# A change to a kernel

A Trainium2 kernel in Tile. Each change is traced through the code before it is run; then its result is given, and at the end why.

## The inputs

From the reference program:

~~~python
D_MODEL = 1024
BATCH = 1
SEQ = 512
DEPTH = 2
CHUNK = 64
Q_BLOCK = 128
PLE_DIM = 256
RMS_EPS = 1e-6
SSM_GROUP_CH = 16
SSM_GROUPS = 16
SSM_WIDTH = SSM_GROUPS * SSM_GROUP_CH
SSM_STATE = 64
FOX_HEADS = 4
FOX_HEAD_DIM = 64
MLA_HEADS = 4
MLA_NOPE_DIM = 64
MLA_ROPE_DIM = 32
MLA_V_DIM = 64
MLA_Q_LORA = 192
MLA_KV_LORA = 128
ROPE_BASE = 10000.0
CHK_HEADS = 4
CHK_HEAD_DIM = 64
LEFT_CHUNKS = 8
REL_CLIP = 256
N_BRANCHES = 4
BRANCH_WIDTH = 256
IN_SIZES = (SSM_WIDTH,
            FOX_HEADS * FOX_HEAD_DIM, FOX_HEADS * FOX_HEAD_DIM, FOX_HEADS * FOX_HEAD_DIM, FOX_HEADS,
            MLA_Q_LORA, MLA_KV_LORA, MLA_ROPE_DIM,
            CHK_HEADS * CHK_HEAD_DIM, CHK_HEADS * CHK_HEAD_DIM, CHK_HEADS * CHK_HEAD_DIM)
D_IN = sum(IN_SIZES)
D_FF = 2816
N_EXPERTS = 8
TOP_K = 2
D_FF_EXPERT = 1408
MOE_BLOCK = 256
N_DENSE = (DEPTH + 1) // 2
N_MOE = DEPTH // 2
kernel_name = "hybrid_streaming_encoder_block"
~~~

The reference program's inputs, by name, type and shape:

~~~text
x: float32 [1, 512, 1024]
p: float32 [2, 1, 512, 256]
positions: int32 [1, 512]
w_in: float32 [2, 1024, 2148]
ssm_a_re: float32 [2, 16, 64]
ssm_a_im: float32 [2, 16, 64]
ssm_log_dt: float32 [2, 16]
ssm_b_re: float32 [2, 16, 64, 16]
ssm_b_im: float32 [2, 16, 64, 16]
ssm_c_re: float32 [2, 16, 16, 64]
ssm_c_im: float32 [2, 16, 16, 64]
ssm_d: float32 [2, 16, 16]
ssm_w_glu: float32 [2, 256, 256]
fox_b_f: float32 [2, 4]
mla_g_q: float32 [2, 192]
mla_w_uq: float32 [2, 192, 384]
mla_g_kv: float32 [2, 128]
mla_w_ukv: float32 [2, 128, 512]
chk_rel_bias: float32 [2, 4, 513]
w_branch: float32 [2, 4, 256, 1024]
w_gate: float32 [2, 4, 1024, 1024]
b_gate: float32 [2, 4, 1024]
w_o: float32 [2, 1024, 1024]
g_mix: float32 [2, 1024]
g_ffn: float32 [2, 1024]
ffn_w1: float32 [1, 1024, 2816]
ffn_w3: float32 [1, 1024, 2816]
ffn_w2: float32 [1, 2816, 1024]
moe_w_router: float32 [1, 1024, 8]
moe_b_router: float32 [1, 8]
moe_w1: float32 [1, 8, 1024, 1408]
moe_w3: float32 [1, 8, 1024, 1408]
moe_w2: float32 [1, 8, 1408, 1024]
g_ple: float32 [2, 1024]
ple_w_gate: float32 [2, 1024, 1024]
ple_w_up: float32 [2, 256, 1024]
g_final: float32 [1024]
~~~

## The kernel

This version passes the check below. Parts that the changes do not touch are left out, as marked.

~~~python
import math
from contextlib import ExitStack
import numpy as np
import concourse.bass as bass
import concourse.tile as tile
from concourse import mybir
from concourse._compat import with_exitstack
F = mybir.dt.float32
FR = mybir.dt.float32r
BF = mybir.dt.bfloat16
I32 = mybir.dt.int32
AF = mybir.ActivationFunctionType
OP = mybir.AluOpType
AX = mybir.AxisListType
PSUM = bass.MemoryType.PSUM
DRAM = bass.MemoryType.DRAM
D = 1024
S = 512
NT = 4
NK = 8
LAYERS = 2
FF = 2816
FE = 1408
NE = 8
EPS = 1e-6
NEG = -1.0e30
TWO_PI = 2.0 * math.pi
C1 = 6.28125
C2 = float(np.float32(np.floor((TWO_PI - C1) * 2.0 ** 19) / 2.0 ** 19))
# ... lines 30 to 37 stand in the diff
    act = nc.scalar.activation
    tt = nc.vector.tensor_tensor
    ts = nc.vector.tensor_scalar
    stt = nc.vector.scalar_tensor_tensor
    gts = nc.gpsimd.tensor_scalar
    gtt = nc.gpsimd.tensor_tensor
    mm = nc.tensor.matmul
    def new_pool(name, bufs=1, space=None, side="left"):
        if space is None:
            return tc.tile_pool(name=name, bufs=bufs, side=side, reuse_waits="tile")
        return tc.tile_pool(name=name, bufs=bufs, space=space)
    def pool(name, bufs, space=None):
        return ctx.enter_context(new_pool(name, bufs, space))
    const = pool("const", 1)
    stat = pool("stat", 1)
    wp = pool("wp", 4)
    tmp = pool("tmp", 2)
    small = pool("small", 2)
    pa = pool("pa", 4, PSUM)
    pb = pool("pb", 4, PSUM)
    dr = pool("dr", 1, DRAM)
    def bank_a():
        return pa.tile([128, 512], F, name="a", tag="a")
    def bank_b():
        return pb.tile([128, 512], F, name="b", tag="b")
    X = []
    for t in range(NT):
# ... lines 65 to 71 stand in the diff
    sgn = cst[:, 385:386]
    qa_a, qa_b = cst[:, 386:387], cst[:, 387:388]
    ka_a, ka_b = cst[:, 388:389], cst[:, 389:390]
    iota8 = cst[:, 392:400]
    rev8 = cst[:, 400:408]
# ... lines 77 to 82 stand in the diff
        raw = p.tile([128, slot], F, name="wraw", tag=tag + "raw", bufs=raw_bufs)
        hi = p.tile([128, slot], FR, name="whi", tag=tag + "hi", bufs=bufs)
        lo = p.tile([128, slot], FR, name="wlo", tag=tag + "lo", bufs=bufs)
        r = raw[:, :n]
        if len(src.shape) == 3:
            r = r.rearrange("p (a b) -> p a b", a=src.shape[1])
        nc.sync.dma_start(out=r, in_=src)
        act(hi[:, :n], raw[:, :n], AF.Copy)
        tt(out=lo[:, :n], in0=raw[:, :n], in1=hi[:, :n].bitcast(F), op=OP.subtract)
        h, l = hi[:, :n], lo[:, :n]
        if len(shape) == 3:
            h = h.rearrange("p (a b) -> p a b", a=shape[1])
            l = l.rearrange("p (a b) -> p a b", a=shape[1])
        if len(shape) == 4:
            h = h.rearrange("p (a b c) -> p a b c", a=shape[1], b=shape[2])
            l = l.rearrange("p (a b c) -> p a b c", a=shape[1], b=shape[2])
        return h, l
    def at(w, *i):
        return w[0][i], w[1][i]
    ALL = slice(None)
    def mm3(o, a, b, start, stop):
        mm(o, a[0], b[0], start=start, stop=False)
        mm(o, a[0], b[1], start=False, stop=False)
        mm(o, a[1], b[0], start=False, stop=stop)
    def split(ps, hi, lo, scale=None):
        if scale is None:
            act(hi, ps, AF.Copy)
            tt(out=lo, in0=ps, in1=hi.bitcast(F), op=OP.subtract)
        else:
            act(hi, ps, AF.Copy, scale=scale)
            stt(lo, ps, scale, hi.bitcast(F), op0=OP.mult, op1=OP.subtract)
# ... lines 114 to 118 left out
    def norm_rows(t, gb, xn):
        ss = small.tile([128, 1], F, name="ss", tag="ss", bufs=4)
        act(xn, X[t], AF.Square, accum_out=ss)
        r = rstd_of(ss, 1, D)
        stt(xn, X[t], r[:, 0:1], gb, op0=OP.mult, op1=OP.mult)
    def gain_rows(src, np_):
        gb = np_.tile([128, D], F, name="gb", tag="gb", bufs=1)
        nc.sync.dma_start(out=gb, in_=src.to_broadcast([128, D]))
        return gb
    def to_T(xn, t, hT):
        for h in range(2):
            ps = bank_b()
            for k in range(4):
                nc.tensor.transpose(ps[:, k * 128:(k + 1) * 128],
                                    xn[:, (4 * h + k) * 128:(4 * h + k + 1) * 128], ident)
            p3 = ps.rearrange("p (k q) -> p k q", k=4)
# ... lines 135 to 153 left out
        ts(n, n, MAGIC, None, op0=OP.subtract)
# ... lines 155 to 167 left out
    def setup():
# ... lines 169 to 188 left out
        with new_pool("sp", side="right") as sp:
# ... lines 190 to 193 left out
            def T(nm):
                return sp.tile(sh3, F, name=nm)
            dt, mag, th, sn, cs, t1, t2, den, nr = (T("s" + str(i)) for i in range(9))
# ... lines 197 to 231 left out
    def s5_prep(l, h):
        hs = slice(4 * h, 4 * h + 4)
        with new_pool("s5p", side="right") as p:
# ... lines 235 to 292 left out
            e1 = p.tile([128, 4, 64], F, name="e1", tag="bz")
# ... lines 294 to 398 left out
        ps = bank_a()
# ... lines 400 to 413 left out
    def rows_t(chunks, nper, width, hT, nk, consume, **kw):
        ws = [load(chunks(c), [128, min(nper, nk - c * nper), width], **kw) for c in range((nk + nper - 1) // nper)]
# ... lines 416 to 422 left out
    def residual(h):
        def f(t, ps):
            xs = X[t][:, h * 512:(h + 1) * 512]
            tt(out=xs, in0=xs, in1=ps, op=OP.add)
        return f
    def attention(ap, kind, qT, kT, V, vh, yps, a, T):
        for b in range(4):
# ... lines 430 to 438 left out
            src = s
            if kind == "chk":
                sb = ap.tile([128, S], F, name="sb", tag="sb", bufs=2)
                tt(out=sb[:, :n], in0=s[:, :n], in1=T[:, S - n:S], op=OP.add)
                src = sb
# ... lines 444 to 459 left out
    def mixer(l, first):
        with ExitStack() as mx_stack:
# ... lines 462 to 467 left out
            A = [ab.tile([128, S], F, name=f"A{m}") for m in range(NK)]
# ... lines 469 to 473 left out
            def gates(bi, dst):
                g = []
                for m in range(NK):
# ... lines 477 to 480 left out
                    t_ = dst(m)
# ... lines 482 to 484 left out
            def product(bi, yT, g, first):
                for m in range(NK):
                    if m % 4 == 0:
                        wb = load(I["w_branch"][l, bi, m // 4], [128, 2, 512])
# ... lines 489 to 574 left out
            def unit_chk(pr, V, yT):
# ... lines 576 to 584 left out
                for a in range(2):
                    h = 2 * pr + a
                    T = ap.tile([128, S], F, name="T", tag="T", bufs=2)
# ... lines 588 to 609 left out
            def unit_mla(pr, V, yT):
                qs = [qk_tile(f"mq{a}") for a in range(2)]
                ks = [qk_tile(f"mk{a}") for a in range(2)]
                sc = 96.0 ** -0.5
                for i in range(2):
                    ps = bank_a()
                    ws = slice((2 * i + pr) * 128, (2 * i + pr) * 128 + 128)
# ... lines 617 to 646 left out
            def ring(m):
# ... lines 648 to 677 left out
    def ffn(l):
        with new_pool("hp") as hp, ExitStack() as fs:
            hT = norm_T(I["g_ffn"][l:l + 1, :], hp)
            fp = fs.enter_context(new_pool("ffn"))
            for half in range(2):
                G = []
                for f in range(11):
                    fi = half * 11 + f
                    pss = []
                    for w_ in ("ffn_w1", "ffn_w3"):
# ... lines 688 to 693 left out
                        pss.append(ps)
                    t_ = fp.tile([128, S], F, name="t", tag="t", bufs=2)
                    act(t_, pss[0], AF.Silu)
                    tt(out=t_, in0=t_, in1=pss[1], op=OP.mult)
                    g = (fp.tile([128, S], FR, name="g_hi", bufs=12), fp.tile([128, S], FR, name="g_lo", bufs=12))
                    split(t_, g[0], g[1])
                    G.append(g)
                def dn(ps, f, t, w):
                    q = slice(t * 128, (t + 1) * 128)
                    mm3(ps, at(G[f], ALL, q), at(w, ALL, f % 2, ALL), start=(f == 0), stop=(f == 10))
                def src(h, f):
                    return I["ffn_w2"][half, h, :, f:f + min(2, 11 - f), :]
                for h in range(2):
                    if half == 0 or h == 0:
                        pss = [bank_b() for _ in range(NT)]
                        for f in range(11):
                            if f % 2 == 0:
                                w = load(src(h, f), [128, min(2, 11 - f), 512])
# ... lines 712 to 715 left out
                    else:
                        ws = [load(src(h, f), [128, min(2, 11 - f), 512], pool=fp, bufs=6) for f in range(0, 11, 2)]
                        for t in range(NT):
                            ps = bank_b()
                            for f in range(11):
                                dn(ps, f, t, ws[f // 2])
                            residual(h)(t, ps)
    def ple(l):
        with new_pool("hp") as hp, ExitStack() as fs:
            hT = norm_T(I["g_ple"][l:l + 1, :], hp)
            pp = fs.enter_context(new_pool("ple"))
            U = pp.tile([128, NT, D], F, name="U")
            pT = load(I["pT"][l], [128, 2, S])
            for h in range(2):
                w = load(I["ple_w_up"][l, h], [128, 2, 512])
                for t in range(NT):
                    q = slice(t * 128, (t + 1) * 128)
                    ps = bank_a()
                    for k in range(2):
                        mm3(ps, at(pT, ALL, k, q), at(w, ALL, k, ALL), start=(k == 0), stop=(k == 1))
                    act(U[:, t, h * 512:(h + 1) * 512], ps, AF.Copy, scale=0.5)
            def con(h):
                def f(t, ps):
                    t_ = pp.tile([128, S], F, name="t", tag="t", bufs=3)
                    act(t_, ps, AF.Tanh, scale=0.5)
                    stt(t_, t_, 1.0, U[:, t, h * 512:(h + 1) * 512], op0=OP.add, op1=OP.mult)
                    xs = X[t][:, h * 512:(h + 1) * 512]
                    tt(out=xs, in0=xs, in1=t_, op=OP.add)
# ... lines 744 to 760 stand in the diff
            return rt.tile([128, NT, NE], F, name=nm)
        def T2(nm):
            return rt.tile([128, NT], F, name=nm)
        def bt(a):
# ... lines 765 to 776 stand in the diff
            hT = norm_T(I["g_ffn"][l:l + 1, :], hp, rows_out=hd)
            w = load(I["moe_w_router"], [128, NK, NE])
            ps = bank_a()
            for k in range(NK):
                mm3(ps[0:8], at(w, ALL, k, ALL), at(hT, ALL, k, ALL), start=(k == 0), stop=(k == NK - 1))
        lgT = rt.tile([8, S], F, name="lgT")
        nc.vector.tensor_copy(lgT, ps[0:8])
        ps = bank_a()
        for t in range(NT):
# ... lines 786 to 792 stand in the diff
            fi = T2(f"fi{i}")
            nc.vector.tensor_reduce(out=m_, in_=L, axis=AX.X, op=OP.max)
            tt(out=o_, in0=L, in1=bt(m_), op=OP.is_equal)
            tt(out=o_, in0=o_, in1=be(rev8), op=OP.mult)
            nc.vector.tensor_reduce(out=fi, in_=o_, axis=AX.X, op=OP.max)
            tt(out=o_, in0=be(rev8), in1=bt(fi), op=OP.is_equal)
            if i == 0:
                stt(L, o_, -3.0e38, L, op0=OP.mult, op1=OP.add)
            oh.append(o_)
            mv.append(m_)
        sel = rt.tile([128, NT, NE], BF, name="sel")
        tt(out=sel, in0=oh[0], in1=oh[1], op=OP.add)
        ps = bank_b()
        for t in range(NT):
            o = ps[:, t * 8:(t + 1) * 8]
            for u in range(t):
                mm(o, onesm_b, sel[:, u, :], start=(u == 0), stop=False)
            mm(o, tri_b, sel[:, t, :], start=(t == 0), stop=True)
        for t in range(NT):
            mm(ps[:, 32:40], onesm_b, sel[:, t, :], start=(t == 0), stop=(t == NT - 1))
        pc = rt.tile([128, 40], F, name="pc")
# ... lines 814 to 875 stand in the diff
        ts(g1, g2, 1.0, None, op0=OP.add)
# ... lines 877 to 1012 stand in the diff
        stack.close()
    def dump(i):
        if dbg is not None:
            for t in range(NT):
                nc.sync.dma_start(out=dbg[i, t * 128:(t + 1) * 128, :], in_=X[t])
    def final():
        with new_pool("fin") as fp:
            gb = gain_rows(I["g_final"], fp)
            for t in range(NT):
                xn = fp.tile([128, D], F, name="xn", bufs=2)
                norm_rows(t, gb, xn)
                nc.sync.dma_start(out=out[t * 128:(t + 1) * 128, :], in_=xn)
    stop = I.get("_stop", 99)
    n = 0
    for l in range(LAYERS):
        for fn in ((lambda: mixer(l, l == 0)), (lambda: ffn(l) if l % 2 == 0 else moe(l // 2, l)), (lambda: ple(l))):
            if n >= stop:
                break
            fn()
            dump(n)
            n += 1
            if n == 1:
                clear_rows()
    final()
def layout(inp):
    f = {k: np.asarray(v) for k, v in inp.items()}
    L = LAYERS
    o = {}
    C = np.ascontiguousarray
    o["x"] = C(f["x"].reshape(S, D))
    o["pT"] = C(f["p"].reshape(L, S, 2, 128).transpose(0, 3, 2, 1)).reshape(L, 128, 1024)
    o["positions"] = C(f["positions"].reshape(1, S))
    w = f["w_in"]
    cols = [w[..., 0:256], w[..., 256:512], w[..., 512:768], w[..., 1380:1636], w[..., 1636:1892]]
    wt = np.concatenate(cols, axis=-1)
    o["w_in_T"] = C(wt.reshape(L, 8, 128, 10, 128).transpose(0, 3, 2, 1, 4)).reshape(L, 10, 128, 1024)
    tk = w[..., 1024:1380]
    o["w_in_tk"] = C(tk.reshape(L, 4, 2, 128, 356).transpose(0, 1, 3, 2, 4)).reshape(L, 4, 128, 712)
    vv = np.stack([w[..., 768:1024], w[..., 1892:2148]], axis=1)
    o["w_in_v"] = C(vv.reshape(L, 2, 2, 4, 128, 256).transpose(0, 1, 2, 4, 3, 5)).reshape(L, 2, 2, 128, 1024)
    def st(a):
        return a.reshape(L, 8, 2, 64)
    are = st(f["ssm_a_re"]).transpose(0, 2, 3, 1).reshape(L, 128, 8)
    aim = st(f["ssm_a_im"]).transpose(0, 2, 3, 1).reshape(L, 128, 8)
    ldt = st(np.repeat(f["ssm_log_dt"][:, :, None], 64, axis=2)).transpose(0, 2, 3, 1).reshape(L, 128, 8)
    o["ssm_par"] = C(np.stack([are, aim, ldt], axis=2))
    bz = np.zeros((L, 2, 64, 2, 8, 2, 16), np.float32)
    cz = np.zeros((L, 2, 64, 2, 8, 2, 16), np.float32)
    for c, (b, cc) in enumerate(((f["ssm_b_re"], f["ssm_c_re"]), (f["ssm_b_im"], f["ssm_c_im"]))):
        b = b.reshape(L, 8, 2, 64, 16)
        cc = cc.reshape(L, 8, 2, 16, 64)
# ... lines 1064 to 1066 left out
    o["ssm_b"] = C(bz.reshape(L, 128, 2, 8, 32))
    o["ssm_c"] = C(cz.reshape(L, 128, 2, 8, 32))
    d = f["ssm_d"].reshape(L, 8, 32).transpose(0, 2, 1)
    o["ssm_dz"] = C(np.tile(d, (1, 4, 1)))
    o["ssm_w_glu"] = f["ssm_w_glu"]
    o["fox_b_f"] = f["fox_b_f"]
    o["mla_g"] = C(np.concatenate([f["mla_g_q"], f["mla_g_kv"]], axis=1))
    uq = f["mla_w_uq"].reshape(L, 192, 4, 96)
    nope = uq[..., :64]
    pe = uq[..., 64:]
    sw = np.concatenate([pe[..., 16:], pe[..., :16]], axis=-1)
    parts = [nope[:, :, 0:2].reshape(L, 192, 128), nope[:, :, 2:4].reshape(L, 192, 128)]
    for pr in range(2):
        a = pe[:, :, 2 * pr:2 * pr + 2].reshape(L, 192, 64)
        b = sw[:, :, 2 * pr:2 * pr + 2].reshape(L, 192, 64)
        parts.append(np.concatenate([a, b], axis=-1))
    uq = np.concatenate(parts, axis=-1)
    uqp = np.zeros((L, 256, 512), np.float32)
    uqp[:, :192] = uq
    o["mla_w_uq"] = C(uqp.reshape(L, 2, 128, 512).transpose(0, 2, 1, 3))
    ukv = f["mla_w_ukv"].reshape(L, 128, 4, 128)
    o["mla_w_ukv"] = C(np.concatenate([ukv[..., :64].reshape(L, 128, 256), ukv[..., 64:].reshape(L, 128, 256)], axis=-1))
    p_ = np.arange(128)[:, None]
    j_ = np.arange(512)[None, :]
    idx = np.clip(p_ + 384 - j_, -256, 256) + 256
    o["chk_T"] = C(f["chk_rel_bias"][:, :, idx])
    o["w_gate"] = C(f["w_gate"].reshape(L, 4, 8, 128, 8, 128).transpose(0, 1, 4, 3, 2, 5)).reshape(L, 4, 8, 128, 1024)
    o["b_gate"] = C(f["b_gate"].reshape(L, 4, 8, 128).transpose(0, 3, 1, 2))
    o["w_branch"] = C(f["w_branch"].reshape(L, 4, 2, 128, 2, 512).transpose(0, 1, 4, 3, 2, 5)).reshape(L, 4, 2, 128, 1024)
    def rows(a):
        return C(a.reshape(L, 4, 2, 128, 2, 512).transpose(0, 4, 1, 3, 2, 5)).reshape(L, 2, 4, 128, 1024)
    o["w_o"] = rows(f["w_o"])
    o["ple_w_gate"] = rows(f["ple_w_gate"])
    o["ple_w_up"] = C(f["ple_w_up"].reshape(L, 2, 128, 2, 512).transpose(0, 3, 2, 1, 4)).reshape(L, 2, 128, 1024)
    for nm in ("ffn_w1", "ffn_w3"):
        o[nm] = C(f[nm][0].reshape(8, 128, 22, 128).transpose(2, 1, 0, 3)).reshape(22, 128, 1024)
    o["ffn_w2"] = C(f["ffn_w2"][0].reshape(2, 11, 128, 2, 512).transpose(0, 3, 2, 1, 4))
# ... lines 1104 to 1118 stand in the diff
    c[:, 256:384] = (i[:, None] < i[None, :])
    c[:, 384] = INV_FREQ[(i % 32) % 16]
    c[:, 385] = np.where((i % 32) < 16, -1.0, 1.0)
    even = (i % 32) == 0
    c[:, 386], c[:, 387] = ~even, even
    c[:, 388], c[:, 389] = -even.astype(np.float32), ~even
    c[:, 392:400] = np.arange(8)
    c[:, 400:408] = 8 - np.arange(8)
    c[:, 408:412] = i[:, None] + 128 * np.arange(4)
# ... lines 1128 to 1133 stand in the diff
def kernel(**inputs):
    import concourse.bacc as _bacc
    from concourse.bass_utils import run_bass_kernel_spmd as _run
    nc = _bacc.Bacc("TRN2", target_bir_lowering=False, num_devices=1)
    arrays, aps = {}, {}
    for name, a in layout(inputs).items():
        a = np.ascontiguousarray(a)
        arrays[f"in_{name}"] = a
        aps[name] = nc.dram_tensor(f"in_{name}", a.shape, mybir.dt.from_np(a.dtype), kind="ExternalInput").ap()
    out = nc.dram_tensor("out_0", (S, D), F, kind="ExternalOutput").ap()
    with tile.TileContext(nc) as tc:
        trunk(tc, aps, out)
    r = _run(nc, [arrays], core_ids=[0])
    return np.asarray(r.results[0]["out_0"]).reshape(1, S, D)
~~~

## The check

Each version is built for the chip and then run in the instruction-level simulator with its race detector on. The run must end, and the outputs must be finite and agree with the reference within bounds. A version can fail by a data race, a semaphore race, a deadlock, NaN or inf, wrong values, a read of memory that it has not written, or a refusal by the build. The simulator fills memory that was never written with NaN and refuses most reads of bytes that still belong to an earlier tile. Tile gives a tile its slot at its first write; tiles of one tag take their slots in the order in which the code first writes them, while other ready work may be reordered; a deadlock over slots is found when the kernel is built. The race detector takes semaphore waits and drains, with what follows from them, as order. Queue order serves between TensorE's matmuls and transposes, except in the row-tile case below; on another engine it does not order a compute instruction's write after an earlier compute instruction's read, whatever the distance. It also counts as data races, when nothing orders them, two engines on one PSUM bank and 32-partition quadrant, reads included; two matmuls from different row tiles of one tiling mode into one bank and quadrant; and two Pool instructions in which different Q7 cores both read or both write the same 16 partitions, the cores being counted from each operand's start partition. A wait on an engine's compute instruction covers its earlier compute instructions. Most reads of SBUF or PSUM bytes last written under another tensor's name are refused, padding included.

## Change 1, to the kernel above

~~~diff
--- before.py
+++ after.py
@@ -30,8 +30,9 @@
 C3 = TWO_PI - C1 - C2
 MAGIC = 12582912.0
 PI_LO = 3.1415925
-FCH = [(0, 384), (384, 384), (768, 384), (1152, 256)]
-NI = 20
+FCH = [(0, 512), (512, 512), (1024, 384)]
+NX = 6
+NR = NE * 192 + NX * 128
 @with_exitstack
 def trunk(ctx, tc, I, out, dbg=None):
     nc = tc.nc
@@ -65,7 +66,7 @@
         x_t = stat.tile([128, D], F, name=f"x{t}")
         nc.sync.dma_start(out=x_t, in_=I["x"][t * 128:(t + 1) * 128, :])
         X.append(x_t)
-    cst = const.tile([128, 528], F, name="cst")
+    cst = const.tile([128, 720], F, name="cst")
     nc.sync.dma_start(out=cst, in_=I["consts"])
     ident = cst[:, 0:128]
     invf = cst[:, 384:385]
@@ -77,6 +78,7 @@
     tokid = cst[:, 408:412]
     ones8 = cst[:, 428:436]
     mhalf = cst[:, 492:500]
+    iota192 = cst[:, 528:720]
     def load(src, shape, pool=None, bufs=None, raw_bufs=2, slot=1024, tag="w"):
         n = int(np.prod(shape[1:]))
         p = wp if pool is None else pool
@@ -744,17 +746,17 @@
                 return f
             rows_k(lambda c: I["ple_w_gate"][l, 0, c], 2, 512, hT, NK, con(0))
             rows_t(lambda c: I["ple_w_gate"][l, 1, c], 2, 512, hT, NK, con(1), pool=pp, bufs=4)
-    yd = dr.tile([NI * 128, D], F, name="yd")
+    yd = dr.tile([NR, D], F, name="yd")
     def clear_rows():
         with new_pool("zr", side="right") as zp:
             z = zp.tile([128, D], F, name="z0")
             nc.gpsimd.memset(z, 0.0)
-            for i in range(8, NI):
-                nc.gpsimd.dma_start(out=yd[i * 128:(i + 1) * 128, :], in_=z)
+            for r in range(NE * 128, NR, 128):
+                nc.sync.dma_start(out=yd[r:r + 128, :], in_=z)
     def moe(j, l):
         hd = dr.tile([S, D], F, name="hd")
-        tb = dr.tile([128 * NI, 1], I32, name="tb")
-        ie_d = dr.tile([1, 4], I32, name="ie_d")
+        tb = dr.tile([NR, 1], I32, name="tb")
+        ie_d = dr.tile([1, 8], I32, name="ie_d")
         stack = ExitStack()
         rt = stack.enter_context(new_pool("rt"))
         def T3(nm):
@@ -765,12 +767,14 @@
             return a.unsqueeze(2).to_broadcast([128, NT, NE])
         def be(a):
             return a.unsqueeze(1).to_broadcast([128, NT, NE])
-        zero = rt.tile([128, NI], I32, name="zero")
+        zero = rt.tile([128, NR // 128], I32, name="zero")
         nc.gpsimd.memset(zero, 0)
-        tb2 = tb.rearrange("(p i) o -> p (i o)", p=128)
-        nc.sync.dma_start(out=tb2, in_=zero)
+        nc.sync.dma_start(out=tb.rearrange("(p i) o -> p (i o)", p=128), in_=zero)
         tok_i = rt.tile([128, NT], I32, name="tok_i")
         nc.vector.tensor_copy(tok_i, tokid)
+        tk2 = rt.tile([128, NT, 2], BF, name="tk2")
+        nc.vector.tensor_copy(tk2[:, :, 0], tokid[:, 0:1].to_broadcast([128, NT]))
+        tt(out=tk2[:, :, 1], in0=tokid, in1=tokid[:, 0:1].to_broadcast([128, NT]), op=OP.subtract)
         rb = rt.tile([128, NE], F, name="rb")
         nc.sync.dma_start(out=rb, in_=I["moe_b_router"][j:j + 1, :].to_broadcast([128, NE]))
         with new_pool("hp") as hp:
@@ -786,7 +790,7 @@
             nc.tensor.transpose(ps[:, t * 8:(t + 1) * 8], lgT[:, t * 128:(t + 1) * 128], ident[0:8, 0:8])
         L = T3("L")
         tt(out=L, in0=ps[:, 0:32].rearrange("p (t e) -> p t e", t=NT), in1=be(rb), op=OP.add)
-        oh, mv, w3 = [], [], T3("w3")
+        oh, mv = [], []
         for i in range(2):
             m_ = T2(f"m{i}")
             o_ = T3(f"oh{i}")
@@ -814,62 +818,255 @@
         nc.vector.tensor_copy(pc, ps[:, 0:40])
         pos = pc[:, 0:32].rearrange("p (t e) -> p t e", t=NT)
         cnt = pc[:, 32:40]
+        ief = rt.tile([1, 16], F, name="ief")
+        iei = rt.tile([1, 16], I32, name="iei")
+        nc.vector.tensor_copy(iei[:, 0:8], cnt[0:1])
+        posm = T3("posm")
+        stt(posm, sel, -4096.0, pos, op0=OP.mult, op1=OP.add)
+        TI = rt.tile([128, NE, 2], I32, name="TI")
+        def token_ids(es):
+            ps = bank_b()
+            for e in es:
+                oh_e = rt.tile([128, NT, 192], BF, name="oh_e", tag="oh_e", bufs=2)
+                for t in range(NT):
+                    ts(oh_e[:, t, :], iota192, posm[:, t, e:e + 1], None, op0=OP.is_equal)
+                for b, (c0, c1) in enumerate(((0, 128), (128, 192))):
+                    for t in range(NT):
+                        mm(ps[0:c1 - c0, e * 4 + 2 * b:e * 4 + 2 * b + 2], oh_e[:, t, c0:c1], tk2[:, t, :],
+                           start=(t == 0), stop=(t == NT - 1))
+            e0, e1 = es[0], es[-1] + 1
+            for b, n in enumerate((128, 64)):
+                p4 = ps[0:n, e0 * 4:e1 * 4].rearrange("p (e b c) -> p e b c", b=2, c=2)
+                tif = rt.tile([128, NE], F, name="tif", tag="tif", bufs=2)
+                nc.vector.tensor_reduce(out=tif[0:n, e0:e1], in_=p4[:, :, b, :], axis=AX.X, op=OP.add)
+                nc.vector.tensor_copy(TI[0:n, e0:e1, b], tif[0:n, e0:e1])
+        p = stack.enter_context(new_pool("moe"))
+        def gather(n, idx, tag):
+            xg = p.tile([n, D], F, name=tag, tag=tag)
+            nc.gpsimd.indirect_dma_start(out=xg, out_offset=None, in_=hd,
+                                         in_offset=bass.IndirectOffsetOnAxis(ap=idx, axis=0))
+            return xg
+        def gathers(e):
+            if e < NE:
+                XG[e] = gather(128, TI[:, e, 0:1], "xa"), gather(64, TI[0:64, e, 1:2], "xb")
+        def pair(shape, nm):
+            return p.tile(shape, FR, name=nm + "_hi"), p.tile(shape, FR, name=nm + "_lo")
+        XG = {}
+        NRING, NRAW = 12, 4
+        ring = [(wp.tile([128, 1024], FR, name="whi", tag="whi"), wp.tile([128, 1024], FR, name="wlo", tag="wlo"))
+                for _ in range(4)]
+        ring += [pair([128, 1024], f"r{i}") for i in range(NRING - 4)]
+        raws = [wp.tile([128, 1024], F, name="wraw", tag="wraw", bufs=2) for _ in range(2)]
+        raws += [p.tile([128, 1024], F, name=f"raw{i}") for i in range(NRAW - 2)]
+        pa_ = [bank_a() for _ in range(4)]
+        pd = [bank_b() for _ in range(2)]
+        pdb, pub = bank_b(), bank_b()
+        heA = [pair([128, NK, 128], f"heA{i}") for i in range(2)]
+        heB = [pair([128, NK, 64], f"heB{i}") for i in range(2)]
+        tA = [p.tile([128, 512], F, name=f"tA{i}") for i in range(2)]
+        tB = [p.tile([128, 512], F, name=f"tB{i}") for i in range(2)]
+        gA = [pair([128, 4, 128], f"gA{i}") for i in range(2)]
+        gB = [pair([128, 4, 64], f"gB{i}") for i in range(2)]
+        SEQ = []
+        for i in (0, 1, 0, 2, 1, 2):
+            up_ = not (i in [x[1] for x in SEQ])
+            if up_:
+                SEQ += [("u", i, k) for k in range(NK)]
+            else:
+                SEQ += [("d", i, f) for f in range(FCH[i][1] // 128)]
+        NP = len(SEQ)
+        def weights(n, er=None):
+            kind, i, k = SEQ[n % NP]
+            e = n // NP
+            if kind == "u":
+                a = (I["moe_w13a"], i) if i < 2 else (I["moe_w13b"], 0)
+                src = a[0][e, a[1], k] if er is None else a[0][bass.ds(er, 1), a[1], k].rearrange("o p f -> p (o f)")
+                w = 2 * FCH[i][1]
+            else:
+                f = FCH[i][0] + k * 128
+                src = I["moe_w2"][e, f:f + 128, :] if er is None else \
+                    I["moe_w2"][bass.ds(er, 1), f:f + 128, :].rearrange("o p f -> p (o f)")
+                w = 1024
+            raw, (hi, lo) = raws[n % NRAW], ring[n % NRING]
+            nc.sync.dma_start(out=raw[:, :w], in_=src)
+            act(hi[:, :w], raw[:, :w], AF.Copy)
+            tt(out=lo[:, :w], in0=raw[:, :w], in1=hi[:, :w].bitcast(F), op=OP.subtract)
+        def rows_T(xg, he, banks):
+            n = xg.shape[0]
+            per = 512 // n
+            for h in range(NK // per):
+                for k in range(per):
+                    nc.tensor.transpose(banks[h][:, k * n:(k + 1) * n],
+                                        xg[:, (per * h + k) * 128:(per * h + k + 1) * 128], ident[0:n, 0:n])
+                p3 = banks[h].rearrange("p (k q) -> p k q", k=per)
+                split(p3, he[0][:, per * h:per * h + per, :], he[1][:, per * h:per * h + per, :])
+        def tokens(e):
+            if e < NE:
+                rows_T(XG[e][0], heA[e % 2], (pa_[2], pa_[3]))
+                rows_T(XG[e][1], heB[e % 2], (pa_[1],))
+        def piece(n, b, he):
+            kind, i, k = SEQ[n % NP]
+            hi, lo = ring[n % NRING]
+            fw = FCH[i][1]
+            if kind == "u":
+                w = [(hi[:, x * fw:(x + 1) * fw], lo[:, x * fw:(x + 1) * fw]) for x in range(2)]
+                st = (he[0][:, k, :], he[1][:, k, :])
+                dst = (pa_[2 * (i % 2)][:, :fw], pa_[2 * (i % 2) + 1][:, :fw]) if b == 0 else \
+                    (pub[0:64, :fw], pub[64:128, :fw])
+                first, last = k == 0, k == NK - 1
+            else:
+                w = [(hi[:, x * 512:(x + 1) * 512], lo[:, x * 512:(x + 1) * 512]) for x in range(2)]
+                g = (gA, gB)[b][i % 2]
+                st = (g[0][:, k, :], g[1][:, k, :])
+                dst = (pd[0], pd[1]) if b == 0 else (pdb[0:64], pdb[64:128])
+                first, last = i == 0 and k == 0, i == 2 and k == fw // 128 - 1
+            for q, (sa, sb) in enumerate(((0, 0), (0, 1), (1, 0))):
+                for x in range(2):
+                    mm(dst[x], st[sa], w[x][sb], start=first and q == 0, stop=last and q == 2)
+        def evac(i, b):
+            fw = FCH[i][1]
+            if b == 0:
+                act(tA[i % 2][:, :fw], pa_[2 * (i % 2)][:, :fw], AF.Silu)
+                tt(out=tA[i % 2][:, :fw], in0=tA[i % 2][:, :fw], in1=pa_[2 * (i % 2) + 1][:, :fw], op=OP.mult)
+            else:
+                act(tB[i % 2][64:128, :fw], pub[0:64, :fw], AF.Silu)
+                tt(out=tB[i % 2][0:64, :fw], in0=tB[i % 2][64:128, :fw], in1=pub[64:128, :fw], op=OP.mult)
+        def turn(i, b):
+            nb = FCH[i][1] // 128
+            n, t_, bank, g = ((128, tA, pa_[2 * (i % 2)], gA), (64, tB, pub, gB))[b]
+            g = g[i % 2]
+            for f in range(nb):
+                nc.tensor.transpose(bank[:, f * n:(f + 1) * n], t_[i % 2][0:n, f * 128:(f + 1) * 128], ident[0:n, 0:n])
+            split(bank[:, :nb * n].rearrange("p (k q) -> p k q", k=nb), g[0][:, 0:nb, :], g[1][:, 0:nb, :])
+        def put(rows, b):
+            if b == 0:
+                ye = p.tile([128, D], F, name="ye")
+                act(ye[:, 0:512], pd[0], AF.Copy)
+                nc.vector.tensor_copy(ye[:, 512:1024], pd[1])
+                nc.sync.dma_start(out=rows, in_=ye)
+            else:
+                yb = p.tile([128, 512], F, name="yb")
+                act(yb, pdb, AF.Copy)
+                for h in range(2):
+                    nc.sync.dma_start(out=rows[:, h * 512:(h + 1) * 512], in_=yb[64 * h:64 * h + 64])
+        def expert(e, both, he=None, hb=None, total=NE * NP, base=None, er=None):
+            base = e * NP if base is None else base
+            state = {"b": 0, "n": 0}
+            tasks = []
+            def done():
+                while state["n"] < (min(state["a"], state["b"]) if both else state["a"]):
+                    n = base + state["n"] + NRING
+                    if n < total:
+                        weights(n, er)
+                    state["n"] += 1
+            state["a"] = 0
+            def A(j):
+                piece(base + j, 0, he)
+                state["a"] = j + 1
+                if SEQ[j][0] == "u" and SEQ[j][2] == NK - 1:
+                    evac(SEQ[j][1], 0)
+                done()
+            def B(j):
+                if not both:
+                    return
+                piece(base + j, 1, hb)
+                state["b"] = j + 1
+                if SEQ[j][0] == "u" and SEQ[j][2] == NK - 1:
+                    evac(SEQ[j][1], 1)
+                done()
+            def T(i, b):
+                if b == 0 or both:
+                    turn(i, b)
+            for j in range(8):
+                A(j)
+                if j >= 2:
+                    B(j - 2)
+            B(6)
+            B(7)
+            for j in range(8):
+                A(8 + j)
+                if j == 1:
+                    T(0, 0)
+                if j == 2:
+                    T(0, 1)
+                if j >= 4:
+                    B(8 + j - 4)
+            for j in range(4, 8):
+                B(8 + j)
+            for j in range(4):
+                A(16 + j)
+                B(16 + j)
+                if j == 1:
+                    T(1, 0)
+                    T(1, 1)
+            for j in range(8):
+                A(20 + j)
+                if j >= 2:
+                    B(20 + j - 2)
+            B(26)
+            B(27)
+            for j in range(4):
+                A(28 + j)
+                B(28 + j)
+                if j == 1:
+                    T(2, 0)
+                    T(2, 1)
+                if j == 2 and er is None:
+                    tokens(e + 1)
+            for j in range(3):
+                A(32 + j)
+            for j in range(3):
+                B(32 + j)
+            if both:
+                put(yd[NE * 128 + e * 64:NE * 128 + e * 64 + 64, :], 1)
+        for t_ in pa_ + pd + [pdb, pub]:
+            nc.vector.memset(t_[:, 0:1], 0.0)
+        for t_ in tA + tB:
+            nc.gpsimd.memset(t_[:, 0:1], 0.0)
+        for pr_ in heA + heB + gA + gB:
+            for t_ in pr_:
+                nc.gpsimd.memset(t_[:, 0, 0:1].bitcast(F), 0.0)
+        token_ids([0])
+        gathers(0)
+        for n in range(NRING):
+            weights(n)
+        token_ids(list(range(1, NE)))
+        cv = [nc.values_load(iei[:, e:e + 1], min_val=0, max_val=S) for e in range(NE)]
+        tokens(0)
         nx = rt.tile([128, NE], F, name="nx")
         inc = rt.tile([128, NE], F, name="inc")
-        base = rt.tile([128, NE], F, name="base")
-        ts(nx, cnt, 256.0, None, op0=OP.is_gt)
-        stt(nx, cnt, 384.0, nx, op0=OP.is_gt, op1=OP.add)
+        ts(nx, cnt, 192.0, None, op0=OP.is_gt)
+        stt(nx, cnt, 320.0, nx, op0=OP.is_gt, op1=OP.add)
+        stt(nx, cnt, 448.0, nx, op0=OP.is_gt, op1=OP.add)
         nc.vector.tensor_tensor_scan(out=inc, data0=ones8, data1=nx, initial=0.0, op0=OP.mult, op1=OP.add)
-        tt(out=base, in0=inc, in1=nx, op=OP.subtract)
-        qd, q2, item, rem, w1_ = T3("qd"), T3("q2"), T3("item"), T3("rem"), T3("w1_")
-        bi = rt.tile([128, NE], F, name="bi")
-        stt(bi, base, 7.0, iota8, op0=OP.add, op1=OP.subtract)
-        ts(q2, pos, 256.0, None, op0=OP.is_ge)
-        ts(qd, pos, 128.0, None, op0=OP.is_ge)
-        ts(item, qd, 8.0, None, op0=OP.mult)
-        tt(out=w1_, in0=q2, in1=be(bi), op=OP.mult)
-        tt(out=item, in0=item, in1=w1_, op=OP.add)
-        tt(out=item, in0=item, in1=be(iota8), op=OP.add)
-        stt(w1_, pos, 384.0, q2, op0=OP.is_ge, op1=OP.add)
-        tt(out=qd, in0=qd, in1=w1_, op=OP.add)
-        stt(w1_, w1_, 1.0, q2, op0=OP.mult, op1=OP.mult)
-        tt(out=item, in0=item, in1=w1_, op=OP.add)
-        stt(rem, qd, -128.0, pos, op0=OP.mult, op1=OP.add)
-        stt(w1_, rem, float(NI), item, op0=OP.mult, op1=OP.add)
-        addr = rt.tile([128, 2, NT], I32, name="addr")
+        c2 = rt.tile([128, NE], F, name="c2")
+        tt(out=c2, in0=inc, in1=nx, op=OP.subtract)
+        stt(c2, c2, 2.0, iota8, op0=OP.mult, op1=OP.subtract)
+        ts(c2, c2, 7.0, 64.0, op0=OP.add, op1=OP.mult)
+        c1 = rt.tile([128, NE], F, name="c1")
+        ts(c1, iota8, -64.0, 896.0, op0=OP.mult, op1=OP.add)
+        w1_, w3 = T3("w1_"), T3("w3")
+        stt(w3, be(iota8), 128.0, pos, op0=OP.mult, op1=OP.add)
+        stt(w1_, pos, 128.0, be(c1), op0=OP.is_ge, op1=OP.mult)
+        tt(out=w3, in0=w3, in1=w1_, op=OP.add)
+        stt(w1_, pos, 192.0, be(c2), op0=OP.is_ge, op1=OP.mult)
+        tt(out=w3, in0=w3, in1=w1_, op=OP.add)
         slot = rt.tile([128, 2, NT], I32, name="slot")
-        def pick(src, dst, nm):
-            for i in range(2):
-                pk = T3(f"pk{nm}{i}")
-                tt(out=pk, in0=src, in1=oh[i], op=OP.mult)
-                fi = T2(f"pf{nm}{i}")
-                nc.vector.tensor_reduce(out=fi, in_=pk, axis=AX.X, op=OP.add)
-                nc.vector.tensor_copy(dst[:, i, :], fi)
-        pick(w1_, addr, "a")
-        scs = []
         for i in range(2):
-            for t in range(NT):
-                sc = nc.gpsimd.indirect_dma_start(
-                    out=tb, out_offset=bass.IndirectOffsetOnAxis(ap=addr[:, i, t:t + 1], axis=0),
-                    in_=tok_i[:, t:t + 1], in_offset=None)
-                for o in scs:
-                    tc.declare_no_dep(sc.ins, o.ins, reason="slots are distinct")
-                scs.append(sc)
-        TI = rt.tile([128, NI], I32, name="TI")
-        nc.sync.dma_start(out=TI, in_=tb2)
-        ief = rt.tile([1, 16], F, name="ief")
-        nc.vector.tensor_copy(ief[:, 0:8], cnt[0:1])
-        ie = rt.tile([1, 4, NE], F, name="ie")
-        tt(out=ie, in0=inc[0:1].unsqueeze(1).to_broadcast([1, 4, NE]),
-           in1=iota8[0:1, 0:4].unsqueeze(2).to_broadcast([1, 4, NE]), op=OP.is_le)
-        nc.vector.tensor_reduce(out=ief[:, 8:12], in_=ie, axis=AX.X, op=OP.add)
-        ts(ief[:, 8:12], ief[:, 8:12], 7.0, None, op0=OP.min)
-        nc.vector.tensor_copy(ief[:, 12:13], inc[0:1, 7:8])
-        iei = rt.tile([1, 16], I32, name="iei")
-        nc.vector.tensor_copy(iei[:, 0:13], ief[:, 0:13])
-        nc.sync.dma_start(out=ie_d, in_=iei[:, 8:12])
-        stt(w3, item, 128.0, rem, op0=OP.mult, op1=OP.add)
-        pick(w3, slot, "s")
+            pk = T3(f"pk{i}")
+            tt(out=pk, in0=w3, in1=oh[i], op=OP.mult)
+            fi = T2(f"pf{i}")
+            nc.vector.tensor_reduce(out=fi, in_=pk, axis=AX.X, op=OP.add)
+            nc.vector.tensor_copy(slot[:, i, :], fi)
+        ie = rt.tile([1, 8, NE], F, name="ie")
+        tt(out=ie, in0=inc[0:1].unsqueeze(1).to_broadcast([1, 8, NE]),
+           in1=iota8[0:1].unsqueeze(2).to_broadcast([1, 8, NE]), op=OP.is_le)
+        nc.vector.tensor_reduce(out=ief[:, 0:8], in_=ie, axis=AX.X, op=OP.add)
+        ts(ief[:, 0:8], ief[:, 0:8], 7.0, None, op0=OP.min)
+        nc.vector.tensor_copy(ief[:, 8:9], inc[0:1, 7:8])
+        iex = rt.tile([1, 16], I32, name="iex")
+        nc.vector.tensor_copy(iex[:, 0:9], ief[:, 0:9])
+        nc.sync.dma_start(out=ie_d, in_=iex[:, 0:8])
         g1, g2 = T2("g1"), T2("g2")
         tt(out=g2, in0=mv[1], in1=mv[0], op=OP.subtract)
         act(g2, g2, AF.Exp)
@@ -877,136 +1074,37 @@
         nc.vector.reciprocal(g1, g1)
         tt(out=g2, in0=g2, in1=g1, op=OP.mult)
         gate = (g1, g2)
-        p = stack.enter_context(new_pool("moe"))
-        def gather(idx):
-            xg = p.tile([128, D], F, name="xg", bufs=2)
-            nc.gpsimd.indirect_dma_start(out=xg, out_offset=None, in_=hd,
-                                         in_offset=bass.IndirectOffsetOnAxis(ap=idx, axis=0))
-            return xg
-        def rows_T(xg, b):
-            he = (p.tile([128, NK, 128], FR, name=f"he_hi{b}", bufs=2 - b),
-                  p.tile([128, NK, 128], FR, name=f"he_lo{b}", bufs=2 - b))
-            for h in range(2):
-                ps = bank_a()
-                for k in range(4):
-                    nc.tensor.transpose(ps[:, k * 128:(k + 1) * 128],
-                                        xg[:, (4 * h + k) * 128:(4 * h + k + 1) * 128], ident)
-                p3 = ps.rearrange("p (k q) -> p k q", k=4)
-                split(p3, he[0][:, 4 * h:4 * h + 4, :], he[1][:, 4 * h:4 * h + 4, :])
-            return he
-        def load13(src, fw):
-            return load(src, [128, 2, 2, fw], pool=p, bufs=6, raw_bufs=2, slot=1536, tag="x")
-        def up(he, ws, fw, b):
-            ps1, ps3 = bank_a(), bank_a()
-            for c in range(4):
-                for a in range(2):
-                    k = 2 * c + a
-                    for x_, ps in enumerate((ps1, ps3)):
-                        mm3(ps[:, :fw], at(he, ALL, k, ALL), at(ws[c], ALL, a, x_, ALL),
-                            start=(k == 0), stop=(k == NK - 1))
-            t_ = p.tile([128, 384], F, name="t", tag=f"t{b}", bufs=2)
-            act(t_[:, :fw], ps1[:, :fw], AF.Silu)
-            tt(out=t_[:, :fw], in0=t_[:, :fw], in1=ps3[:, :fw], op=OP.mult)
-            return t_
-        def turn(t_, fw, b):
-            nb = fw // 128
-            ps = bank_a()
-            for i in range(nb):
-                nc.tensor.transpose(ps[:, i * 128:(i + 1) * 128], t_[:, i * 128:(i + 1) * 128], ident)
-            g = (p.tile([128, 3, 128], FR, name=f"ge_hi{b}", bufs=2 - b), p.tile([128, 3, 128], FR, name=f"ge_lo{b}", bufs=2 - b))
-            split(ps[:, :fw].rearrange("p (k q) -> p k q", k=nb), g[0][:, 0:nb, :], g[1][:, 0:nb, :])
-            return g
-        def down(py, g, ws, i):
-            nb = FCH[i][1] // 128
-            for f in range(nb):
-                for h in range(2):
-                    mm3(py[h], at(g, ALL, f, ALL), at(ws[f], ALL, slice(h * 512, (h + 1) * 512)),
-                        start=(i == 0 and f == 0), stop=(i == 3 and f == nb - 1))
-        def put(py, rows):
-            ye = p.tile([128, D], F, name="ye", bufs=1)
-            act(ye[:, 0:512], py[0], AF.Copy)
-            nc.vector.tensor_copy(ye[:, 512:1024], py[1])
-            nc.sync.dma_start(out=rows, in_=ye)
-        def src13(e, i, c):
-            return I["moe_w13a"][e, i, c] if i < 3 else I["moe_w13b"][e, c]
-        def load2(e, i):
-            f0, fw = FCH[i]
-            return [load(I["moe_w2"][e, f * 128:(f + 1) * 128, :], [128, D]) for f in range(f0 // 128, (f0 + fw) // 128)]
-        steps = [(e, i) for e in range(NE) for i in range(4)]
-        W13, W2, HE, TT, PY, CV, XG = {}, {}, {}, {}, {}, {}, {}
-        def prefetch(s, c):
-            if s < len(steps):
-                e, i = steps[s]
-                W13.setdefault(s, []).append(load13(src13(e, i, c), FCH[i][1]))
-        def tokens(e):
-            if e < NE:
-                xs = [gather(TI[:, e + 8 * b:e + 8 * b + 1]) for b in range(2)]
-                HE[e, 0] = rows_T(xs[0], 0)
-                XG[e] = xs[1]
-        tokens(0)
-        for c in range(2):
-            prefetch(0, c)
-        def back(s, b):
-            e, i = steps[s]
-            g = turn(TT[s, b], FCH[i][1], b)
-            down(PY[e, b], g, W2[s], i)
-            if i == 3:
-                put(PY[e, b], yd[(e + 8 * b) * 128:(e + 8 * b + 1) * 128, :])
-        for s in range(len(steps) + 1):
-            if s < len(steps):
-                e, i = steps[s]
-                fw = FCH[i][1]
-                for c in range(2, 4):
-                    prefetch(s, c)
-                if i == 0:
-                    PY[e, 0] = [bank_b() for _ in range(2)]
-                    HE[e, 1] = rows_T(XG[e], 1)
-                    CV[e] = nc.values_load(iei[:, e:e + 1], min_val=0, max_val=S)
-            if s > 0:
-                W2[s - 1] = load2(*steps[s - 1])
-                back(s - 1, 0)
-            if s < len(steps):
-                TT[s, 0] = up(HE[e, 0], W13[s], fw, 0)
-            for c in range(2):
-                prefetch(s + 1, c)
-            if s > 0 and (s == len(steps) or i == 0):
-                with tc.If(CV[steps[s - 1][0]] > 128):
-                    back(s - 1, 1)
-            if s < len(steps):
-                if i == 0:
-                    PY[e, 1] = [bank_b() for _ in range(2)]
-                with tc.If(CV[e] > 128):
-                    if i > 0:
-                        back(s - 1, 1)
-                    TT[s, 1] = up(HE[e, 1], W13[s], fw, 1)
-                if i == 2:
-                    tokens(e + 1)
-        nex = nc.values_load(iei[:, 12:13], min_val=0, max_val=4)
+        scs = []
+        for i in range(2):
+            for t in range(NT):
+                sc = nc.gpsimd.indirect_dma_start(
+                    out=tb, out_offset=bass.IndirectOffsetOnAxis(ap=slot[:, i, t:t + 1], axis=0),
+                    in_=tok_i[:, t:t + 1], in_offset=None)
+                for o in scs:
+                    tc.declare_no_dep(sc.ins, o.ins, reason="slots are distinct")
+                scs.append(sc)
+        for e in range(NE):
+            gathers(e + 1)
+            with tc.If(cv[e] > 128) as c:
+                expert(e, True, heA[e % 2], heB[e % 2])
+            with c.Else():
+                expert(e, False, heA[e % 2])
+            put(yd[e * 128:(e + 1) * 128, :], 0)
+        nex = nc.values_load(iex[:, 8:9], min_val=0, max_val=NX)
         with tc.For_i(0, nex, 1) as it:
             e1 = p.tile([1, 1], I32, name="e1")
             nc.sync.dma_start(out=e1, in_=ie_d[:, bass.ds(it, 1)])
             er = nc.values_load(e1, engines=[mybir.EngineType.SP], min_val=0, max_val=7)
             ti = p.tile([128, 1], I32, name="ti")
-            nc.sync.dma_start(out=ti, in_=tb2[:, bass.ds(it + 16, 1)])
-            he = rows_T(gather(ti[:, 0:1]), 1)
-            py = [bank_b() for _ in range(2)]
-            for i, (f0, fw) in enumerate(FCH):
-                ws = []
-                for c in range(4):
-                    if i < 3:
-                        a = I["moe_w13a"][bass.ds(er, 1), i, c]
-                    else:
-                        a = I["moe_w13b"][bass.ds(er, 1), c]
-                    ws.append(load13(a.rearrange("o p f -> p (o f)"), fw))
-                t_ = up(he, ws, fw, 1)
-                w2 = [load(I["moe_w2"][bass.ds(er, 1), f * 128:(f + 1) * 128, :].rearrange("o p f -> p (o f)"), [128, D])
-                      for f in range(f0 // 128, (f0 + fw) // 128)]
-                g = turn(t_, fw, 1)
-                down(py, g, w2, i)
-            put(py, yd[bass.ds(it * 128 + 2048, 128), :])
+            nc.sync.dma_start(out=ti, in_=tb[bass.ds(it * 128 + NE * 192, 128), :])
+            rows_T(gather(128, ti[:, 0:1], "xa"), heA[0], (pa_[2], pa_[3]))
+            for n in range(NRING):
+                weights(n, er)
+            expert(0, False, heA[0], total=NP, er=er)
+            put(yd[bass.ds(it * 128 + NE * 192, 128), :], 0)
         for i in range(2):
             for t in range(NT):
-                yg = p.tile([128, D], F, name="yg", tag="xg", bufs=2)
+                yg = p.tile([128, D], F, name="yg", tag=("xa", "ye")[t % 2])
                 nc.gpsimd.indirect_dma_start(out=yg, out_offset=None, in_=yd,
                                              in_offset=bass.IndirectOffsetOnAxis(ap=slot[:, i, t:t + 1], axis=0))
                 stt(X[t], yg, gate[i][:, t:t + 1], X[t], op0=OP.mult, op1=OP.add)
@@ -1104,15 +1202,15 @@
     o["moe_w_router"] = C(f["moe_w_router"][0].reshape(8, 128, 8).transpose(1, 0, 2))
     o["moe_b_router"] = f["moe_b_router"]
     w13 = np.stack([f["moe_w1"][0], f["moe_w3"][0]], axis=2)
-    wa = w13[..., :1152].reshape(NE, 4, 2, 128, 2, 3, 384)
-    o["moe_w13a"] = C(wa.transpose(0, 5, 1, 3, 2, 4, 6)).reshape(NE, 3, 4, 128, 1536)
-    wb = w13[..., 1152:].reshape(NE, 4, 2, 128, 2, 256)
-    o["moe_w13b"] = C(wb.transpose(0, 1, 3, 2, 4, 5)).reshape(NE, 4, 128, 1024)
+    wa = w13[..., :1024].reshape(NE, 8, 128, 2, 2, 512)
+    o["moe_w13a"] = C(wa.transpose(0, 4, 1, 2, 3, 5)).reshape(NE, 2, 8, 128, 1024)
+    wb = w13[..., 1024:].reshape(NE, 8, 128, 2, 1, 384)
+    o["moe_w13b"] = C(wb.transpose(0, 4, 1, 2, 3, 5)).reshape(NE, 1, 8, 128, 768)
     o["moe_w2"] = f["moe_w2"][0]
     for nm in ("g_mix", "g_ffn", "g_ple"):
         o[nm] = f[nm]
     o["g_final"] = C(f["g_final"].reshape(1, D))
-    c = np.zeros((128, 528), np.float32)
+    c = np.zeros((128, 720), np.float32)
     i = np.arange(128)
     c[:, 0:128] = np.eye(128)
     c[:, 128:256] = (i[None, :] > i[:, None])
@@ -1128,6 +1226,7 @@
     c[:, 412:428] = np.arange(16)
     c[:, 428:492] = 1.0
     c[:, 492:500] = -0.5
+    c[:, 528:720] = np.arange(192) - 4096
     o["consts"] = c
     return o
 INV_FREQ = np.power(10000.0, -np.arange(0, 32, 2) / 32.0).astype(np.float32)
~~~

### Trace

1. The diff, in order.
- Constants: `FCH` becomes three chunks (512, 512, 384); `NX = 6`; `NR = NE * 192 + NX * 128` replaces `NI`.
- `cst` grows to 720 columns, and `iota192` views columns 528 to 719.
- `yd` and `tb` get `NR` rows, and `ie_d` gets 8 entries. `clear_rows` clears with `nc.sync` DMAs.
- Routing: new `tk2`, `posm`, `TI [128, 8, 2]`, `token_ids` (one `bank_b()` per call) and a new slot formula for `w3`.
- Expert body: a ring of 12 weight pairs (4 from `wp`), 4 raw tiles, fixed `heA/heB/tA/tB/gA/gB`, and fixed banks `pa_` (4 of tag "a") and `pd`, `pdb`, `pub` (4 of tag "b").
- Initial memsets, then `token_ids([0])`, `gathers(0)`, 12 weight loads and `token_ids` for experts 1 to 7.
- Loop over experts with `tc.If`/`Else`; overflow loop with `For_i`; final gather through tags "xa" and "ye".
- `layout`: `moe_w13a`, `moe_w13b` and the constants are rewritten.

2. Sizes. `FCH` sums to 1408. `NR` is 1536 + 768 = 2304 = 18·128, so `zero [128, 18]` covers `tb`. `clear_rows` runs r from 1024 to 2176 in steps of 128, ten blocks, covering rows 1024 to 2303. Rows 0 to 1023 are written by `put(yd[e * 128:(e + 1) * 128, :], 0)`. Each gathered row therefore has a writer.

3. `SEQ`. The loop over (0,1,0,2,1,2) gives u0 ×8, u1 ×8, d0 ×4, u2 ×8, d1 ×4, d2 ×3, so `NP` is 35. `expert` uses j = 0–7, 8–15, 16–19, 20–27, 28–31 and 32–34, which match. The host layout gives `moe_w13a` as [e, i, k, 128, 2·512] and `moe_w13b` as [e, 0, k, 128, 768], matching `w = 2 * FCH[i][1]`. No fault here.

4. Token numbers. Is the one-hot correct? `posm` is pos − 4096 where selected, and `iota192` holds c − 4096, so they are equal exactly where pos = c. An unselected token has pos ≥ 0 and never matches a negative value. `tk2` holds the partition index (≤ 127) and 0, 128, 256 or 384, all exact in bf16. Columns e·4 + 2b receive the two parts, and `tensor_reduce` adds them. Each accumulation group ends before the next starts in that bank, so a later `first_mm` that clears bits but not data does no harm, as the Trainium skill's PSUM page has it. Empty places give token 0.

5. Slot arithmetic. With pos in [128,192), `c1` = 896 − 64e, so w3 = 128e + pos + 896 − 64e = 1024 + 64e + (pos − 128). This agrees with `NE * 128 + e * 64`. With pos ≥ 192, `c2` = 64(2·base − e + 7), and the total is 128e + pos + 896 − 64e + 128·base − 64e + 448 = 1344 + 128·base + pos. At pos = 192 that is 1536 + 128·base, the start of the overflow rows. Thresholds 192, 320 and 448 give the item counts. The values close.

6. PSUM slots. `pb = pool("pb", 4, PSUM)` gives tag "b" four banks. Before this hunk, the bank used for `pos` is copied out by `nc.vector.tensor_copy(pc, ps[:, 0:40])`, so it can be released. Then `pd = [bank_b() for _ in range(2)]` and `pdb, pub = bank_b(), bank_b()` name four tiles of tag "b". A slot comes with the first write, so the order of writes decides.

7. The first writes are in `for t_ in pa_ + pd + [pdb, pub]: nc.vector.memset(t_[:, 0:1], 0.0)`. After eight trips `pa_` holds the four "a" slots, and `pd[0]`, `pd[1]`, `pdb`, `pub` hold the four "b" slots. No "b" slot remains.

8. The next calls after the memsets include `token_ids([0])`, whose first line is `ps = bank_b()`. Its first write is `mm(ps[0:c1 - c0, ...], oh_e[:, t, c0:c1], tk2[:, t, :], ...)`. It is the fifth live tile of tag "b" and needs one of the four to be released. When can that be? A tile is released after all of its accessors.
- `pd[0]` and `pd[1]` are written by the `"d"` pieces and read in `put(..., 0)` of every expert and of the overflow loop.
- `pdb` is read in `put(..., 1)` and `pub` in `evac(i, 1)`/`turn(i, 1)`, up to expert 7.
So no release can come before expert 7 has run.

9. Does expert 0 depend on `token_ids([0])`? `token_ids` writes `TI[0:n, e0:e1, b]`; `gathers(0)` reads `TI[:, 0, 0:1]` as the offsets of `xa`; `tokens(0)` transposes `XG[0][0]` and splits it into `heA[0]`; `piece` uses `heA[0]` as the stationary operand of the first up matmul. The down pieces, hence the last uses of `pd`, follow from that through `tA` and `gA`. The matmul into `ps` waits for a slot held by `pd`/`pdb`/`pub`, and those wait for matmuls that wait for `ps`. That is a closed cycle.

10. Could reordering open it? The memsets have no dependence and could be delayed, but tiles of one tag are first written in code order, so the four memset tiles come before `token_ids`'s tile. Could another pool supply the bank? `bank_b` draws only from `pb`, and `pa` is full as well. Could the slot be reused because the memset was the only access so far? The accessors are traced to the end of `moe`, so the release lies after them. The second call, for experts 1 to 7, would meet the same wall.

11. SBUF space, since a refusal for space would also stop the build. Removed pool "moe" per partition: xg 8, he 24, xraw 12, xhi and xlo 72, t 6, ge 9, ye 4, about 135 KiB. New: ring 64, raws 8, heA 16, heB 8, tA and tB 8, gA 8, gB 4, xa and xb 8, ye 4, yb 2, about 130 KiB. `oh_e` adds 3 KiB and `cst` 0.75 KiB. The balance falls by about 1 KiB, so space does not refuse it.

12. Operands of the new lines. `evac(i, 1)` has `tB` at 64 and `pub` at 64 as its inputs, only one of them PSUM, as that page asks of VectorE. `pub[0:64]` and `pub[64:128]` are column tiles of full-height row operands, not different row tiles. GpSimd memsets touch only SBUF tiles, and the PSUM memsets are on VectorE. `wp` tags "whi" and "wlo" take exactly their 4 slots and "wraw" its 2, with no further `load` inside `moe`. Nothing here fails.

13. Weighing. Routing numbers, layout, space and operands close. The bank cycle of steps 6 to 10 is certain on every schedule and independent of data: four "b" tiles are pinned by memsets until the last expert, and the tokens for the first expert need a fifth. The forecast is a deadlock over PSUM slots, found while the kernel is built.

Verdict before the run: it deadlocks (chance of passing: 3 in 100).

### Result

The version deadlocked.

~~~text
DeadlockException: Deadlock detected!
Tile wraw_20031 (needed by I-20034, InstDMACopy from kernel.py::91) is waiting for a slot of tag 'wraw' (without tag= or offset=, a tile's tag is its name) of pool 'wp' (bufs=2); all of that tag's slots are held by wraw_11431, wraw_11432.
Tile b_11491 (needed by I-11497, InstMatmult from kernel.py::835) is waiting for a slot of tag 'b' (without tag= or offset=, a tile's tag is its name) of pool 'pb' (bufs=4); all of that tag's slots are held by b_11439, b_11440, b_11441, b_11442.
Tile oh_e_11569 (needed by I-11570, InstTensorScalarPtr from kernel.py::832) is waiting for a slot of tag 'oh_e' (without tag= or offset=, a tile's tag is its name) of pool 'rt' (bufs=2); all of that tag's slots are held by oh_e_11492, oh_e_11556.
If the tiles on a line above must be live at the same time, raise bufs= for their tag or give some of them another tag.
  line 1243, in kernel: with tile.TileContext(nc) as tc:
~~~

## Trying a fix

Step 8 found it: b_11491 is the `ps` of `token_ids([0])`, wanted by matmul I-11497; b_11439 to b_11442 are `pd`, `pdb` and `pub`, pinned by the memsets. The oh_e and wraw lines are followers. The memsets must come after both `token_ids` calls.

~~~diff
--- before.py
+++ after.py
@@ -1020,6 +1020,4 @@
             if both:
                 put(yd[NE * 128 + e * 64:NE * 128 + e * 64 + 64, :], 1)
-        for t_ in pa_ + pd + [pdb, pub]:
-            nc.vector.memset(t_[:, 0:1], 0.0)
         for t_ in tA + tB:
             nc.gpsimd.memset(t_[:, 0:1], 0.0)
@@ -1032,4 +1030,6 @@
             weights(n)
         token_ids(list(range(1, NE)))
+        for t_ in pa_ + pd + [pdb, pub]:
+            nc.vector.memset(t_[:, 0:1], 0.0)
         cv = [nc.values_load(iei[:, e:e + 1], min_val=0, max_val=S) for e in range(NE)]
         tokens(0)
~~~

Both `token_ids` banks are now first written before the four fixed ones, and each is free once its reduces into `tif` end, so tag "b" never needs a fifth live tile. `tokens(0)` still follows the memsets, and nothing between touches `pa_`. No space is added. The risk is a fault that the deadlock hid: eight count registers held at once, the branch bodies, or a race in the fixed tiles. None shows in the printed lines. Chance of passing: 72 in 100.

The patched version was refused by the build.

~~~text
DOES NOT COMPILE: (Matmult: I-11884)Source Kernel "kernel:"File "kernel.py",line 925 [INTERNAL_ERROR] [NCC_IXCG864] ISA check failed
 6# 0x0000560DE072759B in bin/walrus_driver
[cut]
~~~

### A second try, on top of the first

The first fault is gone: no deadlock is reported, and code generation now refuses a matmul that it hid. Counting down from line 835 of the first message, line 925 is the `mm` in `piece`, for I-11884; the message is cut and names no operand. With `b` 0 it has the shapes of matmuls that pass. With `b` 1 and `x` 1 it writes `pub[64:128]`, and later `pdb[64:128]`, with FR operands. The Trainium skill's PSUM page says float32r matmuls force all column groups, which leaves likely no place for an output from partition 64. A repair must start both halves at partition 0, hence in four banks. `pa_[2:4]` can serve if the whole-tile products use one pair and `turn` uses the idle half-tile pair.

~~~diff
--- before.py
+++ after.py
@@ -861,9 +861,9 @@
         pa_ = [bank_a() for _ in range(4)]
         pd = [bank_b() for _ in range(2)]
-        pdb, pub = bank_b(), bank_b()
+        pdb = [bank_b() for _ in range(2)]
         heA = [pair([128, NK, 128], f"heA{i}") for i in range(2)]
         heB = [pair([128, NK, 64], f"heB{i}") for i in range(2)]
         tA = [p.tile([128, 512], F, name=f"tA{i}") for i in range(2)]
-        tB = [p.tile([128, 512], F, name=f"tB{i}") for i in range(2)]
+        tB = [p.tile([128, 512], F, name="tB0")] * 2
         gA = [pair([128, 4, 128], f"gA{i}") for i in range(2)]
         gB = [pair([128, 4, 64], f"gB{i}") for i in range(2)]
@@ -912,6 +912,5 @@
                 w = [(hi[:, x * fw:(x + 1) * fw], lo[:, x * fw:(x + 1) * fw]) for x in range(2)]
                 st = (he[0][:, k, :], he[1][:, k, :])
-                dst = (pa_[2 * (i % 2)][:, :fw], pa_[2 * (i % 2) + 1][:, :fw]) if b == 0 else \
-                    (pub[0:64, :fw], pub[64:128, :fw])
+                dst = [pa_[2 * b + x][0:(128, 64)[b], :fw] for x in range(2)]
                 first, last = k == 0, k == NK - 1
             else:
@@ -919,5 +918,5 @@
                 g = (gA, gB)[b][i % 2]
                 st = (g[0][:, k, :], g[1][:, k, :])
-                dst = (pd[0], pd[1]) if b == 0 else (pdb[0:64], pdb[64:128])
+                dst = (pd[0], pd[1]) if b == 0 else (pdb[0][0:64], pdb[1][0:64])
                 first, last = i == 0 and k == 0, i == 2 and k == fw // 128 - 1
             for q, (sa, sb) in enumerate(((0, 0), (0, 1), (1, 0))):
@@ -926,13 +925,11 @@
         def evac(i, b):
             fw = FCH[i][1]
-            if b == 0:
-                act(tA[i % 2][:, :fw], pa_[2 * (i % 2)][:, :fw], AF.Silu)
-                tt(out=tA[i % 2][:, :fw], in0=tA[i % 2][:, :fw], in1=pa_[2 * (i % 2) + 1][:, :fw], op=OP.mult)
-            else:
-                act(tB[i % 2][64:128, :fw], pub[0:64, :fw], AF.Silu)
-                tt(out=tB[i % 2][0:64, :fw], in0=tB[i % 2][64:128, :fw], in1=pub[64:128, :fw], op=OP.mult)
+            n = (128, 64)[b]
+            t_ = (tA, tB)[b][i % 2][0:n, :fw]
+            act(t_, pa_[2 * b][0:n, :fw], AF.Silu)
+            tt(out=t_, in0=t_, in1=pa_[2 * b + 1][0:n, :fw], op=OP.mult)
         def turn(i, b):
             nb = FCH[i][1] // 128
-            n, t_, bank, g = ((128, tA, pa_[2 * (i % 2)], gA), (64, tB, pub, gB))[b]
+            n, t_, bank, g = ((128, tA, pa_[2], gA), (64, tB, pa_[3], gB))[b]
             g = g[i % 2]
             for f in range(nb):
@@ -946,8 +943,8 @@
                 nc.sync.dma_start(out=rows, in_=ye)
             else:
-                yb = p.tile([128, 512], F, name="yb")
-                act(yb, pdb, AF.Copy)
-                for h in range(2):
-                    nc.sync.dma_start(out=rows[:, h * 512:(h + 1) * 512], in_=yb[64 * h:64 * h + 64])
+                yb = p.tile([64, D], F, name="yb")
+                act(yb[:, 0:512], pdb[0][0:64], AF.Copy)
+                nc.vector.tensor_copy(yb[:, 512:1024], pdb[1][0:64])
+                nc.sync.dma_start(out=rows, in_=yb)
         def expert(e, both, he=None, hb=None, total=NE * NP, base=None, er=None):
             base = e * NP if base is None else base
@@ -1030,5 +1027,5 @@
             weights(n)
         token_ids(list(range(1, NE)))
-        for t_ in pa_ + pd + [pdb, pub]:
+        for t_ in pa_ + pd + pdb:
             nc.vector.memset(t_[:, 0:1], 0.0)
         cv = [nc.values_load(iei[:, e:e + 1], min_val=0, max_val=S) for e in range(NE)]
~~~

Every FR output of `piece` now starts at partition 0, as the router's `ps[0:8]` does. The count stays at eight banks. Each `turn` follows both `evac` calls of its chunk and precedes the next half-tile product into `pa_[2:4]`, and `tokens` follows the last `turn`. `yb` grows by 2 KiB and the single `tB` gives 2 KiB back. The main risk is another refusal or a race that codegen has so far hidden, since the simulator has not yet run this version. Chance of passing: 68 in 100.

The patched version passed the check.

The run confirms that the build accepts outputs from partition 0 and the check passes; the patched version was not run on a chip. Both faults are cured. The patch gives up alternating banks between chunks. Three claims are too strong: "must come after both" (`token_ids` could borrow a fixed bank), "None shows" (`pub[64:128]` was printed), and "must start both halves at partition 0, hence in four banks" (a zero-padded 128-column operand could fill both halves of one bank).

## Why change 1 failed

The rule for the deadlock, a slot at the first write and kept until the last accessor, comes from the check's description and from Tile's releases. Before the change no tile of tag `b` lasted through the expert loop: each expert took its `PY` banks afresh, after `tensor_copy(pc, ps[:, 0:40])` had emptied the routing bank.

The second fault is one of operands. By the Trainium skill's PSUM page a float32r matmul forces all column groups in its instruction. An output that starts at partition 64 asks for a narrower column position, which fits the ISA refusal; the message itself names no rule. The old `up` and `down` wrote all 128 partitions from partition 0, so the limit was not met.

On a chip. The build stops while the instructions are being ordered, so no program exists and nothing reaches a chip.

The trace in hindsight. The forecast of a deadlock was right. Steps 7 and 8 decided it, and steps 9 and 10 close the cycle.

Step 12 missed a second fault. It accepts `pub[64:128]` as a column tile and ends "Nothing here fails", but the matmuls there are float32r, and the build refused one in `piece`. Step 13's claim that operands close falls with it.



Step 11's sums recount correctly from the printed shapes: about 135 KiB removed and 130 KiB added, then 3.75 KiB for `oh_e` and `cst`. The first result could not test the routing arithmetic of steps 4 and 5; the patched version keeps those lines, and its outputs agreed with the reference.

To carry over. When tiles of a tag are turned into fixed tiles held across a long loop, count the tag's `bufs` against them, and look for any later call that takes a new tile of that tag before the loop that frees them, especially one whose result the loop needs. A cycle found does not clear the rest: check also the dtype of each matmul whose output starts above partition 0.
